# A change to a kernel

A Trainium2 kernel in Tile. Each change is traced through the code before it is run; then its result is given, and at the end why.

## The inputs

From the reference program:

~~~python
D_MODEL = 1024
BATCH = 1
SEQ = 1024
DEPTH = 1
HEAD_DIM = 64
SSM_WIDTH = 3 * D_MODEL // 8
FFT_WIDTH = D_MODEL // 4
ATT_WIDTH = D_MODEL - SSM_WIDTH - FFT_WIDTH
SSM_GROUP = 16
SSM_GROUPS = SSM_WIDTH // SSM_GROUP
SSM_STATE = 64
FFT_HEADS = FFT_WIDTH // HEAD_DIM
N_Q_HEADS = ATT_WIDTH // HEAD_DIM
N_KV_HEADS = 2
GQA_GROUP = N_Q_HEADS // N_KV_HEADS
KV_WIDTH = N_KV_HEADS * HEAD_DIM
IN_WIDTH = SSM_WIDTH + FFT_WIDTH + ATT_WIDTH + 2 * KV_WIDTH
WINDOW = 128
BLOCK = 128
KV_SPAN = 3 * BLOCK
D_FF = ((8 * D_MODEL // 3 + 255) // 256) * 256
DT_MIN = 1e-3
DT_MAX = 1e-1
RMS_EPS = 1e-6
NEG_INF = -1e30
N_ATT_HEADS = 8
ATT_HEAD_DIM = 64
ATT_WIDTH_2 = N_ATT_HEADS * ATT_HEAD_DIM
KV_LATENT = 128
IDX_HEADS = 4
IDX_DIM = 64
TOPK_MAX = 256
Q_BLOCK = 128
N_MLP_GROUPS = 8
MLP_GROUP_DIM = 64
MLP_WIDTH = N_MLP_GROUPS * MLP_GROUP_DIM
CHUNK = 128
MIX_WIDTH = ATT_WIDTH_2 + MLP_WIDTH
D_FF_2 = 2816
DEEPNORM_ALPHA = float((2 * DEPTH) ** 0.25)
LN_EPS = 1e-5
def setup_inputs(seed=0):
    out = dict(first_inputs(seed))
    for name, value in second_inputs(seed + 1).items():
        if name != "x":
            out[name + "_2"] = value
    return out
def setup_inputs(seed=0):
    import zlib
    import numpy as np
    out = dict(_drawn_inputs(seed))
    spreads = {}
    factors = {'lam_re': 6.665, 'kv_norm_g_2': 2.704}
    for name, (base, spread) in spreads.items():
        noise = np.random.default_rng([zlib.crc32(name.encode()), seed]).standard_normal(out[name].shape)
        drawn = base * np.exp(spread * noise) if base else spread * noise
        out[name] = __import__('jax').numpy.asarray(drawn.astype(out[name].dtype))
    for name, factor in factors.items():
        out[name] = (out[name] * factor).astype(out[name].dtype)
    return out
~~~

## The kernel

This version passes the check below. Parts that the changes do not touch are left out, as marked.

~~~python
from contextlib import ExitStack, contextmanager
from functools import partial
import numpy as np
import concourse.bass as bass
import concourse.tile as tile
from concourse import mybir
F32 = mybir.dt.float32
F32R = mybir.dt.float32r
I32 = mybir.dt.int32
AF = mybir.ActivationFunctionType
OP = mybir.AluOpType
AX = mybir.AxisListType.X
S = 1024
D = 1024
KT = 8
NF = 22
FF = 2816
ALPHA = float(2.0 ** 0.25)
LN_EPS = 1e-5
# ... lines 20 to 25 stand in the diff
        self.later = []
        self.slots = {"raw": [], "wh": [], "wl": []}
        self.cst = ctx.enter_context(tc.tile_pool(name="cst", bufs=1))
        self.xt = ctx.enter_context(tc.tile_pool(name="xt", bufs=1))
        self.accp = ctx.enter_context(tc.tile_pool(name="accp", bufs=1))
        self.dram = ctx.enter_context(tc.tile_pool(name="dram", bufs=1, space=bass.MemoryType.DRAM))
        self.psA = ctx.enter_context(tc.tile_pool(name="psA", bufs=2, space=bass.MemoryType.PSUM))
        self.psB = ctx.enter_context(tc.tile_pool(name="psB", bufs=4, space=bass.MemoryType.PSUM))
        self.xh = self.xt.tile([128, KT, S], F32R, name="xh")
        self.xl = self.xt.tile([128, KT, S], F32R, name="xl")
        self.acc = self.accp.tile([128, 8, 1024], F32, name="acc")
        self.ident = self.cst.tile([128, 128], F32, name="ident")
        self.nc.sync.dma_start(out=self.ident, in_=C["ident"])
    @contextmanager
    def weights(self, raws, parts):
        with self.tc.tile_pool(name=f"wp{len(self.slots['raw'])}", bufs=1, reuse_waits="tile", side="right") as wp:
            had = {k: list(v) for k, v in self.slots.items()}
# ... lines 43 to 50 left out
    def bankA(self, shape, dt=F32):
        return self.psA.tile(shape, dt, name="bA", tag="bA")
    def bankB(self, shape, dt=F32):
        return self.psB.tile(shape, dt, name="bB", tag="bB")
    def copy(self, out, in_, scale=None):
        if scale is None:
            self.nc.scalar.activation(out=out, in_=in_, func=AF.Copy)
        else:
            self.nc.scalar.activation(out=out, in_=in_, func=AF.Copy, scale=scale)
    def tt(self, out, a, b, op):
        self.nc.vector.tensor_tensor(out=out, in0=a, in1=b, op=op)
    def ts(self, out, a, s1, op0, s2=None, op1=None):
        if op1 is None:
            self.nc.vector.tensor_scalar(out=out, in0=a, scalar1=s1, scalar2=None, op0=op0)
        else:
            self.nc.vector.tensor_scalar(out=out, in0=a, scalar1=s1, scalar2=s2, op0=op0, op1=op1)
    def stt(self, out, a, s, b, op0, op1):
        self.nc.vector.scalar_tensor_tensor(out=out, in0=a, scalar=s, in1=b, op0=op0, op1=op1)
# ... lines 69 to 71 left out
    def mm3(self, out, wh, wl, xh, xl, start, stop):
        mm = self.nc.tensor.matmul
        mm(out, lhsT=wh, rhs=xh, start=start, stop=False)
        mm(out, lhsT=wh, rhs=xl, start=False, stop=False)
        mm(out, lhsT=wl, rhs=xh, start=False, stop=stop)
    def acc_tile(self, t, n=None):
        a = self.acc[:, t, :]
        return a if n is None else a.rearrange("p (n d) -> p n d", n=n)
    def raw(self, shape):
        return self.slot("raw", shape, F32)
    def load_cols(self, w, c0, n=256, eng=None):
        r = self.raw([128, KT, n])
        (eng or self.nc.sync).dma_start(out=r, in_=w[:, c0:c0 + n].rearrange("(k p) c -> p k c", p=128))
        return r
# ... lines 86 to 89 left out
    def wsplit(self, src, shape):
        h, l = self.parts(shape)
        with self.tc.high_priority():
            self.split(h, l, src)
        return h, l
# ... lines 95 to 98 left out
    def rsqrt(self, pool, v, n, tag, y=None):
# ... lines 100 to 105 left out
        for _ in range(3):
# ... lines 107 to 115 left out
    def down(self, gs, ws, first, after, tiles=range(8)):
        nc, acc = self.nc, self.acc
        for t in tiles:
            tk = slice(t * 128, (t + 1) * 128)
# ... lines 120 to 137 left out
    def ffn(self, up, loads, w2, first, after, cut, early=None):
# ... lines 139 to 141 left out
        for f in range(0, NF, 2):
# ... lines 143 to 145 left out
            if f == 0 and not first:
                u1 = up(f + 1, *r)
# ... lines 148 to 159 left out
            u1 = up(f + 1, *r)
# ... lines 161 to 164 left out
            else:
                ws = None
# ... lines 167 to 179 left out
    def swiglu(self, w1, w3, w2, ln, last, spill=None, early=None):
        tc, nc = self.tc, self.nc
        xh, xl = self.xh, self.xl
        with tc.tile_pool(name="ff", bufs=1, reuse_waits="tile") as pool:
# ... lines 184 to 207 left out
    def ln_rows(self, ln, scale=1.0):
# ... lines 209 to 218 left out
    def ln_tail(self, pool, ln, eps, last, bufs=5):
        nc, acc = self.nc, self.acc
        gb = []
# ... lines 222 to 260 left out
        ps = self.bankB([128, m])
# ... lines 262 to 286 left out
        ps = self.bankB([128, 8])
# ... lines 288 to 319 left out
        ps = self.bankA([128, 2, 512])
# ... lines 321 to 329 left out
        ps = self.bankB([128, 8])
# ... lines 331 to 340 left out
        ps = self.bankB([8, 128])
# ... lines 342 to 347 left out
    def to_xt(self, xs, pair, xh, xl, pool, scale=None, bias=None, n=KT, at=0):
        nc = self.nc
        tk = slice(pair * 256, pair * 256 + 256)
# ... lines 351 to 367 left out
    def ssm_params(self, pool, tp):
        nc, A, tc = self.nc, self.A, self.tc
        tt, ts, stt = self.tt, self.ts, self.stt
        N = 24
# ... lines 372 to 390 left out
        for i, nm in enumerate(("lam_re", "lam_im")):
# ... lines 392 to 395 left out
        for i, nm in enumerate(("b_re", "b_im")):
            dma(out=Braw[:, i], in_=A[nm][0].rearrange("d (g h) p c -> (h p) (d g) c", h=2))
        for i, nm in enumerate(("c_re", "c_im")):
# ... lines 399 to 554 left out
        nc, tt = self.nc, self.tt
# ... lines 556 to 559 left out
        cs, prep = T([128, 2, 8, 128], "cs"), T([128, 2, 8, 128], "RI")
        U, Tz = T([128, 8, 128], "U"), T([128, 8, 128], "T")
# ... lines 562 to 627 left out
        R, I = RI[:, 0], RI[:, 1]
# ... lines 629 to 693 left out
        ps = self.bankA([128, 2, 512])
# ... lines 695 to 700 left out
        def finish():
            self.tt(sg, sg, yT[m], OP.mult)
            self.split(ch[:, m, :], cl[:, m, :], sg)
# ... lines 704 to 715 left out
        ps = self.bankB([128, 2, 2, 64])
# ... lines 717 to 723 left out
        nc, C, tt = self.nc, self.C, self.tt
        cw = self.cw
        tr = []
        for nm in ("dftc", "dfts"):
# ... lines 728 to 769 left out
    def stack(self, a, b, x):
        t, u = slice(0, 64), slice(64, 128)
        self.copy(a[t], x[t])
        self.copy(b[u], x[u])
        self.tt(a[u], x[t], a[t].bitcast(F32), OP.subtract)
        self.tt(b[t], x[u], b[u].bitcast(F32), OP.subtract)
    def window(self, qT, kz, v, ch, cl, pool, tile, glu, fill):
        nc, A, C = self.nc, self.A, self.C
# ... lines 778 to 782 left out
        Ps, sts = {}, {}
        def scores(n, hs):
            kb = kbs[n]
            W = 128 * len(kb)
            off = (kb[0] - n + 1) * 128
            if n not in Ps:
                Ps[n] = tile()
                sts[n] = pool.tile([128, 5, 6], F32, name="st", tag="st", bufs=3)
            for h in hs:
                kv, j = divmod(h, 3)
                ps = self.bankB([128, 384])
                nc.tensor.matmul(ps[:, :W], lhsT=qT[j][:, n * 128:(n + 1) * 128],
                                 rhs=kz[kv][:, kb[0] * 128:kb[0] * 128 + W], start=True, stop=True)
                nc.vector.tensor_tensor_reduce(out=Ps[n][:, h, :W], in0=ps[:, :W], in1=ba[:, h, off:off + W], scale=1.0,
                                               scalar=sink[:, h:h + 1], op0=OP.add, op1=OP.max,
                                               accum_out=sts[n][:, 0, h:h + 1])
# ... lines 799 to 802 left out
        def exps(n, hs):
            if n > 7:
                return
            P, st, W = Ps[n], sts[n], 128 * len(kbs[n])
            for h in hs:
                p = P[:, h, :W]
                nc.scalar.activation(out=p, in_=p, func=AF.Exp, bias=st[:, 1, h:h + 1], accum_out=st[:, 3, h:h + 1])
            if 5 in hs:
                nc.scalar.activation(out=st[:, 2, :], in_=st[:, 2, :], func=AF.Exp)
# ... lines 812 to 824 left out
        low = glu(2)
# ... lines 826 to 831 left out
            def turn(i):
                if i >= len(kb):
                    return
                pt = self.bankA([128, 6, 128])
                for h in range(6):
                    nc.tensor.transpose(pt[:, h, :], P[:, h, i * 128:(i + 1) * 128], self.ident)
                PTs[i] = pool.tile([128, 6, 128], F32, name="PT", tag="PT", bufs=3)
                self.copy(PTs[i], pt)
            def out(i):
                if i >= len(kb):
                    return
                for kv in range(2):
                    r = slice(kv * 64, kv * 64 + 64)
                    nc.tensor.matmul(po[r].rearrange("p j q -> p (j q)"), lhsT=v[:, kb[i], r],
                                     rhs=PTs[i][:, 3 * kv:3 * kv + 3, :].rearrange("p j q -> p (j q)"),
                                     start=i == 0, stop=i == len(kb) - 1)
# ... lines 848 to 875 left out
    def proj(self, unit, xh, xl):
        h, l = unit
        ps = self.bankA([128, 2, 512])
        for half in range(2):
            c = slice(half * 512, half * 512 + 512)
            for k in range(KT):
                self.mm3(ps[:, half, :], h[:, k, :], l[:, k, :], xh[:, k, c], xl[:, k, c], k == 0, k == KT - 1)
        return ps
    def flat(self, ps):
        return ps.rearrange("p a n -> p (a n)")
    def first(self, gs, sh, pool, room):
        nc = self.nc
        xh, xl = self.xh, self.xl
# ... lines 889 to 906 left out
    def mixer1(self):
        tc, nc, A, cst = self.tc, self.nc, self.A, self.cst
        xh, xl = self.xh, self.xl
# ... lines 910 to 912 left out
        W = {}
        with tc.tile_pool(name="py", bufs=1, reuse_waits="tile") as py:
            yT = [py.tile([128, 1024], F32, name=f"yT{b}") for b in range(3)]
            with tc.tile_pool(name="fp", bufs=1, reuse_waits="tile") as fp:
                with tc.tile_pool(name="p1", bufs=1, reuse_waits="tile") as pp:
                    with tc.tile_pool(name="sp", bufs=1, reuse_waits="tile") as sp:
                        with tc.tile_pool(name="n1", bufs=1, reuse_waits="tile") as pool:
# ... lines 920 to 932 left out
                    def unit(r, j):
                        return self.flat(self.proj(self.wsplit(r[:, :, j * 128:(j + 1) * 128], [128, KT, 128]), xh, xl))
# ... lines 935 to 937 left out
                    with tc.tile_pool(name="ssm", bufs=1, reuse_waits="tile") as pool:
# ... lines 939 to 969 left out
                with tc.tile_pool(name="att", bufs=1, reuse_waits="tile") as pool:
# ... lines 971 to 1006 left out
    def first_norm(self, xs, pool, junk=None):
        ss = pool.tile([128, len(xs)], F32, name="ss", tag="ss", bufs=2)
# ... lines 1009 to 1017 left out
    def residual(self, y, gt, x, out, pool, tag, bufs=5, scratch=None):
        ss = pool.tile([128, 1], F32, name="rss", tag=tag + "s", bufs=2)
# ... lines 1020 to 1038 left out
    def mixer1_out(self, W):
        tc, nc, A = self.tc, self.nc, self.A
        ch, cl = self.xh, self.xl
        self.x1d = self.dram.tile([S, D], F32, name="x1d")
        order = (3, 4, 5, 6, 7, 0, 1, 2)
        with tc.tile_pool(name="wo", bufs=1, reuse_waits="tile") as pool:
# ... lines 1045 to 1056 left out
            for t in range(8):
                x = self.acc_tile(t)
                nc.gpsimd.dma_start(out=x, in_=A["x"][0, t * 128:(t + 1) * 128, :])
                tk = slice(t * 128, (t + 1) * 128)
# ... lines 1061 to 1077 left out
    def ffn1(self):
        tc, nc, A = self.tc, self.nc, self.A
        xh, xl, acc = self.xh, self.xl, self.acc
        wu = A["w_up"][0]
        with tc.tile_pool(name="ffc", bufs=1, reuse_waits="tile") as pool:
# ... lines 1083 to 1092 left out
            def conv(u, ps, j, a, e):
                nc.scalar.activation(out=u[:, a:e], in_=ps[:, a:e], func=AF.Identity, scale=cw[:, 44 + j:45 + j],
                                     bias=cw[:, 132 + j:133 + j])
# ... lines 1096 to 1098 left out
            def up(f, rg, rv):
                j = (f % 2) * 128
                gh, gl = self.gparts(pool)
                us, ps, uv = [], [], []
                def mm(i, half):
                    c = slice(half * 512, half * 512 + 512)
                    h, l = us[i]
                    for k in range(KT):
                        self.mm3(ps[i][:, half, :], h[:, k, :], l[:, k, :], xh[:, k, c], xl[:, k, c], k == 0,
                                 k == KT - 1)
# ... lines 1109 to 1145 left out
            def early(f):
                if f == 0:
                    ma.append(pool.tile([128, 1024], F32, name="ma"))
# ... lines 1149 to 1155 left out
            scr = pool.tile([128, 1024], mybir.dt.bfloat16, name="scr")
            def tail(t):
                if t == 0:
                    gt.append(self.raw([128, 1024]))
                    nc.gpsimd.dma_start(out=gt[0], in_=self.gt_row.to_broadcast([128, 1024]))
                x = self.t4(pool, 5)
                nc.gpsimd.dma_start(out=x, in_=self.x1d[t * 128:(t + 1) * 128, :])
                self.residual(acc[:, t, :], gt[0], x, x, pool, "r2", scratch=scr)
                self.copy(acc[:, t, :], x, scale=2.0 * ALPHA)
                pair.append(x)
                if t % 2:
                    xs = pair[-2:]
                    self.later.append((t + LAG, lambda: self.to_xt(xs, t // 2, xh, xl, pool)))
            self.ffn(up, lambda f: (self.load_cols(wu, f * 128), self.load_cols(wu, FF + f * 128)), A["w_down"][0],
                     True, tail, 3, early)
    def mixer2(self):
        tc, nc, A, C = self.tc, self.nc, self.A, self.C
# ... lines 1173 to 1200 stand in the diff
                kw = self.acc_tile(7)
                copy(kw, ps)
# ... lines 1203 to 1303 stand in the diff
        ps = self.bankA([128, 2, 512])
        r = slice(odd * 64, odd * 64 + 64)
        n = 1 + (W > 512)
        L = W // n
        for a in range(n):
            k = slice(a * L, a * L + L)
            mm(ps[:, a, :L], lhsT=q, rhs=kh[:, k], start=True, stop=False)
            mm(ps[:, a, :L], lhsT=q[r], rhs=kl[r, k], start=False, stop=True)
        return ps[:, :n, :L]
    def topk(self, sc, off, caus, c0, count, pool):
        nc = self.nc
        tt, ts, stt = self.tt, self.ts, self.stt
        B = TOPK_ORDER
        sl = {b: sc[:, off[b]:off[b] + (b + 1) * 128] for b in B}
        dg = {b: sc[:, off[b] + b * 128:off[b] + (b + 1) * 128] for b in B}
        keep = caus[:, 2, :]
# ... lines 1320 to 1331 left out
        def flip(i, b):
            if i < 3:
                ts(sl[b], sl[b], sg[:, i:i + 1], OP.mult)
            else:
                self.copy(sl[b], sl[b], scale=sg[:, i:i + 1])
            tt(dg[b], dg[b], keep, OP.min)
        for i, b in enumerate(B):
            flip(i, b)
        lim, ct = sm(), sm()
        v, cand, ok = (sm(6, I32) for _ in range(3))
        tt(lim, R, nt[:, 6:12], OP.mult)
        tt(lim, lim, nt[:, 12:], OP.add)
        nc.vector.memset(v, 0)
        for bit in range(30, -1, -1):
            ts(cand, v, 1 << bit, OP.bitwise_or)
            for i, b in enumerate(B):
                cf = cand.bitcast(F32)[:, i:i + 1]
                if i < 3:
                    count(b, ct[:, i:i + 1], cf, OP.is_lt)
# ... lines 1351 to 1356 stand in the diff
        one, V = self.ones[:, 0:1], v
        for g in range(2):
            cols = slice(3 * g, 3 * g + 3)
            gB, v, ct = B[cols], V[:, cols], sm(3)
            if g:
                lo, hi, ok = (sm(3, I32) for _ in range(3))
                for i, b in enumerate(gB):
                    count(b, ct[:, i:i + 1], v.bitcast(F32)[:, i:i + 1], OP.is_gt)
                tt(ok, ct, R[:, cols], OP.is_ge)
                ts(lo, v, 0xffff, OP.bitwise_and)
                ts(hi, v, 16, OP.logical_shift_right)
                tt(lo, lo, ok, OP.add)
                ts(ok, lo, 16, OP.logical_shift_right)
# ... lines 1370 to 1383 stand in the diff
                nc.vector.tensor_tensor_scan(out=cum[:, :W], data0=one.to_broadcast([128, W]), data1=e[:, :W],
                                             initial=0.0, op0=OP.mult, op1=OP.add)
# ... lines 1386 to 1391 stand in the diff
        wsT, tri, br = wx[:, 0:8], wx[:, 8], wx[0:8, 9]
        g, b = gb[:, :512], gb[:, 512:]
        wr = wr.rearrange("p (g t) -> p g t", g=8)
        nc.gpsimd.dma_start(out=wr, in_=A["gmlp_ws_2"][0].rearrange("g t s -> t g s"))
        nc.gpsimd.dma_start(out=br, in_=A["gmlp_bs_2"][0])
        nc.gpsimd.dma_start(out=tri, in_=C["tri"])
        ps = self.bankA([128, 8, 128])
        for i in range(8):
            nc.tensor.transpose(ps[:, i, :], wr[:, i, :], self.ident)
        self.tt(wsT, ps, tri[:, None, :].to_broadcast([128, 8, 128]), OP.mult)
        bs = pool.tile([128, 8], F32, name="bs")
        ps = self.bankB([128, 8])
# ... lines 1404 to 1514 stand in the diff
        w = A["w_out_2"][0]
        with tc.tile_pool(name="wo2", bufs=1, reuse_waits="tile") as pool:
            W = []
            for k in range(0, KT, 2):
                r = self.load_rows(w, k * 128)
                for i in range(2):
                    if k + i < 4:
                        W.append(self.wsplit(r[:, i, :], [128, 1024]))
                    else:
                        h = pool.tile([128, 1024], F32R, name=f"oh{k + i}")
                        l = pool.tile([128, 1024], F32R, name=f"ol{k + i}")
                        self.split(h, l, r[:, i, :])
                        W.append((h, l))
            stats = self.stats
            g1, b1 = self.ln_rows(("ln1_g_2", "ln1_b_2"), ALPHA)
            tail = self.ln_tail(pool, ("ln2_g_2", "ln2_b_2"), LN_EPS, False, 4)
            for t in range(8):
                tk = slice(t * 128, (t + 1) * 128)
                nc.sync.dma_start(out=acc[:, t, :], in_=self.x2d[tk, :])
                ps = self.bankA([128, 2, 512])
# ... lines 1535 to 1547 left out
    def run(self):
        with self.weights(2, 2):
            W = self.mixer1()
# ... lines 1551 to 1553 left out
    def rest(self):
        A = self.A
# ... lines 1556 to 1569 left out
def constants():
# ... lines 1571 to 1586 left out
    caus = np.zeros((128, 3, 128), f)
# ... lines 1588 to 1607 left out
def kernel(**inputs):
# ... lines 1609 to 1613 left out
    A = {n: nc.dram_tensor("in_" + n, a.shape, F32, kind="ExternalInput").ap() for n, a in arrays.items()}
    C = {n: nc.dram_tensor("const_" + n, a.shape, F32, kind="ExternalInput").ap() for n, a in consts.items()}
# ... lines 1616 to 1623 left out
~~~

## The check

Each version is built for the chip and then run in the instruction-level simulator with its race detector on. The run must end, and the outputs must be finite and agree with the reference within bounds. A version can fail by a data race, a semaphore race, a deadlock, NaN or inf, wrong values, a read of memory that it has not written, or a refusal by the build. The simulator fills memory that was never written with NaN and refuses most reads of bytes that still belong to an earlier tile. Tile gives a tile its slot at its first write; tiles of one tag take their slots in the order in which the code first writes them, while other ready work may be reordered; a deadlock over slots is found when the kernel is built.

## Change 1, to the kernel above

~~~diff
--- before.py
+++ after.py
@@ -20,6 +20,7 @@
 RMS_EPS = 1e-6
 LAG = 2
 TOPK_ORDER = [7, 3, 2, 6, 5, 4]
+SPARSE_ORDER = [0, 1, 2, 3, 7, 4, 5, 6]
 class Kern:
     def __init__(self, tc, A, C, out, ctx):
         self.tc, self.nc, self.A, self.C, self.out = tc, tc.nc, A, C, out
@@ -1173,28 +1174,47 @@
         xh, xl, acc, ident = self.xh, self.xl, self.acc, self.ident
         w = A["w_in_2"][0]
         tt, ts, stt, copy = self.tt, self.ts, self.stt, self.copy
+        mm, tp = nc.tensor.matmul, nc.tensor.transpose
         off = {}
         n = 0
         for b in range(2, 8):
             off[b] = n
             n += (b + 1) * 128
+        E = mybir.EngineType
         with tc.tile_pool(name="p2", bufs=1, reuse_waits="tile") as p2:
             cc = self.raw([128, 2048])
             cn, cT = cc[:, :1024].rearrange("p (t c) -> p t c", t=8), cc[:, 1024:]
             uk, uv = cc[:, :512], cc[:, 512:1024]
             wi = p2.tile([128, 8, 4], F32, name="wi")
-            with tc.tile_pool(name="p3", bufs=1, reuse_waits="tile") as p3:
+            with tc.tile_pool(name="p3", bufs=1, reuse_waits="tile") as p3, \
+                    tc.manual_schedule(engines={E.PE, E.DVE, E.Activation}):
                 sc = p3.tile([128, n], F32, name="sc")
                 caus = p3.tile([128, 3, 128], F32, name="caus")
                 nc.gpsimd.dma_start(out=caus, in_=C["caus"])
-                def unit(r):
-                    return self.flat(self.proj(self.wsplit(r, [128, KT, 128]), xh, xl))
+                junk = p3.tile([128, 1024], mybir.dt.bfloat16, name="junk")
+                c0 = p3.tile([128, 6], F32, name="c0")
+                kvg = p2.tile([128, 128], F32, name="kvg")
+                nc.gpsimd.dma_start(out=kvg, in_=A["kv_norm_g_2"].to_broadcast([128, 128]))
+                def cut(r):
+                    return self.wsplit(r, [128, KT, 128])
+                def proj(u):
+                    return self.flat(self.proj(u, xh, xl))
+                def turned(x):
+                    ps = self.bankA([128, 8, 128])
+                    for t in range(8):
+                        tp(ps[:, t, :], x[:, t * 128:(t + 1) * 128], ident)
+                    return ps
+                def count(b, out, v, op):
+                    nc.vector.tensor_scalar(out=junk[:, :(b + 1) * 128], in0=sc[:, off[b]:off[b] + (b + 1) * 128],
+                                            scalar1=v, scalar2=None, op0=op, op1=OP.add, accum_out=out)
                 r = self.load_cols(w, 896, 68)
                 h, l = self.parts([128, KT, 128])
                 nc.gpsimd.memset(h[:, :, 68:].bitcast(F32), 0.0)
                 nc.gpsimd.memset(l[:, :, 68:].bitcast(F32), 0.0)
                 self.split(h[:, :, :68], l[:, :, :68], r)
-                ps = self.flat(self.proj((h, l), xh, xl))
+                r = self.load_cols(w, 640, 256)
+                u = cut(r[:, :, 0:128])
+                ps = proj((h, l))
                 kh, kl = self.parts([128, 1024])
                 kd = ps[0:64]
                 copy(kh[0:64], kd)
@@ -1203,101 +1223,186 @@
                 nc.vector.tensor_copy(out=kh[64:128], in_=kh[0:64])
                 for i in range(2):
                     tt(kl[i * 64:i * 64 + 64], kd, kh[0:64].bitcast(F32), OP.subtract)
-                ps = self.bankA([128, 8, 128])
-                for t in range(8):
-                    nc.tensor.transpose(ps[:, t, :], kw[:, t * 128:(t + 1) * 128], ident)
+                iq = p3.tile([128, 4, 1024], F32R, name="iq", tag="q")
+                u1 = cut(r[:, :, 128:256])
+                ps = proj(u)
+                self.stack(iq[:, 0, :], iq[:, 1, :], ps)
+                lat = self.load_cols(w, 512, 128)
+                u = cut(lat)
+                ps = turned(kw)
                 copy(wi, ps[:, :, 64:68], scale=0.5)
-                r = self.load_cols(w, 640, 256)
-                iq = p3.tile([128, 4, 1024], F32R, name="iq", tag="q")
-                for j in range(2):
-                    self.stack(iq[:, 2 * j, :], iq[:, 2 * j + 1, :], unit(r[:, :, j * 128:(j + 1) * 128]))
-                junk = p3.tile([128, 1024], mybir.dt.bfloat16, name="junk")
-                c0 = p3.tile([128, 6], F32, name="c0")
-                def count(b, out, v, op):
-                    nc.vector.tensor_scalar(out=junk[:, :(b + 1) * 128], in0=sc[:, off[b]:off[b] + (b + 1) * 128],
-                                            scalar1=v, scalar2=None, op0=op, op1=OP.add, accum_out=out)
-                for b in range(2, 8):
+                ps = proj(u1)
+                self.stack(iq[:, 2, :], iq[:, 3, :], ps)
+                def index(b, hd):
                     W = (b + 1) * 128
                     s = sc[:, off[b]:off[b] + W]
-                    n = 1 + (W > 512)
-                    for hd in range(4):
-                        ps = self.products(iq[:, hd, b * 128:(b + 1) * 128], hd % 2, kh, kl, W)
-                        rl = p3.tile([128, 1024], F32, name="rl", tag="rl", bufs=2)
-                        nc.scalar.activation(out=rl[:, :W].rearrange("p (a n) -> p a n", a=n), in_=ps, func=AF.Relu,
-                                             scale=0.125)
-                        if hd == 0:
-                            ts(s, rl[:, :W], wi[:, b, 0:1], OP.mult)
+                    ps = self.products(iq[:, hd, b * 128:(b + 1) * 128], hd % 2, kh, kl, W)
+                    rl = p3.tile([128, 1024], F32, name="rl", tag="rl", bufs=2)
+                    nc.scalar.activation(out=rl[:, :W].rearrange("p (a n) -> p a n", a=1 + (W > 512)), in_=ps,
+                                         func=AF.Relu, scale=0.125)
+                    if hd == 0:
+                        ts(s, rl[:, :W], wi[:, b, 0:1], OP.mult)
+                    else:
+                        stt(s, rl[:, :W], wi[:, b, hd:hd + 1], s, OP.mult, OP.add)
+                    if hd == 3:
+                        tt(s[:, b * 128:], s[:, b * 128:], caus[:, 2, :], OP.min)
+                        i = TOPK_ORDER.index(b)
+                        count(b, c0[:, i:i + 1], 0.0, OP.is_ge)
+                def latent():
+                    ct = self.acc_tile(6)
+                    for a in range(2):
+                        c = slice(a * 512, a * 512 + 512)
+                        ps = self.bankB([128, 512])
+                        for k in range(KT):
+                            self.mm3(ps, u[0][:, k, :], u[1][:, k, :], xh[:, k, c], xl[:, k, c], k == 0, k == KT - 1)
+                            if k % 4 == 3:
+                                if k == 7:
+                                    copy(ct[:, c], ps)
+                                yield
+                    ps = turned(ct)
+                    copy(cn, ps)
+                    sq = self.acc_tile(5, 8)
+                    nc.gpsimd.tensor_tensor(out=sq, in0=cn, in1=cn, op=OP.mult)
+                    yield
+                    ss = p2.tile([128, 8], F32, name="css")
+                    nc.vector.tensor_reduce(out=ss, in_=sq, op=OP.add, axis=AX)
+                    ts(ss, ss, 1.0 / 128, OP.mult, LN_EPS, OP.add)
+                    rr = self.rsqrt(p2, ss, 8, "c")
+                    for x in (rr[:, :, None], kvg[:, None, :]):
+                        nc.gpsimd.tensor_tensor(out=cn, in0=cn, in1=x.to_broadcast([128, 8, 128]), op=OP.mult)
+                    yield
+                    ps = turned(cn.rearrange("p t c -> p (t c)"))
+                    copy(cT, ps.rearrange("p a b -> p (a b)"))
+                    for o, nm in ((uk, "w_uk_2"), (uv, "w_uv_2")):
+                        nc.gpsimd.dma_start(out=o.rearrange("c (h d) -> c h d", h=8),
+                                            in_=A[nm][0].rearrange("h c d -> c h d"))
+                    yield
+                zr, zw = {}, {}
+                def zload(q):
+                    zr[q] = self.load_cols(w, 964 + 256 * q, 256)
+                    zw[q] = []
+                def zcut(q):
+                    i = len(zw[q])
+                    zw[q].append(self.wsplit(zr[q][:, 4 * i:4 * i + 4, :], [128, 4, 256]))
+                def zt(q, t):
+                    tk = slice(t * 128, (t + 1) * 128)
+                    ps = self.bankB([128, 256])
+                    for k in range(KT):
+                        hh, ll = (x[:, k % 4, :] for x in zw[q][k // 4])
+                        self.mm3(ps, xh[:, k, tk], xl[:, k, tk], hh, ll, k == 0, k == KT - 1)
+                    nc.scalar.activation(out=acc[:, t, q * 256:(q + 1) * 256], in_=ps, func=AF.Gelu_apprx_tanh)
+                zload(2)
+                lat = latent()
+                S = [(b, hd) for hh in (0, 2) for b in (7, 6, 5, 4, 3, 2) for hd in (hh, hh + 1)]
+                fill = {3: lat, 7: lat, 11: lat, 15: lat, 19: 0, 22: 1}
+                for i, (b, hd) in enumerate(S):
+                    index(b, hd)
+                    if i == 10:
+                        zcut(2)
+                    if i == 14:
+                        zcut(2)
+                    f = fill.get(i)
+                    if f is not None:
+                        if f is lat:
+                            next(lat)
                         else:
-                            stt(s, rl[:, :W], wi[:, b, hd:hd + 1], s, OP.mult, OP.add)
-                    tt(s[:, b * 128:], s[:, b * 128:], caus[:, 2, :], OP.min)
-                    i = TOPK_ORDER.index(b)
-                    count(b, c0[:, i:i + 1], 0.0, OP.is_ge)
-                ct = self.acc_tile(6)
-                copy(ct, unit(self.load_cols(w, 512, 128)))
-                ps = self.bankA([128, 8, 128])
-                for t in range(8):
-                    nc.tensor.transpose(ps[:, t, :], ct[:, t * 128:(t + 1) * 128], ident)
-                kvg = p2.tile([128, 128], F32, name="kvg")
-                nc.gpsimd.dma_start(out=kvg, in_=A["kv_norm_g_2"].to_broadcast([128, 128]))
-                copy(cn, ps)
-                sq = self.acc_tile(5, 8)
-                tt(sq, cn, cn, OP.mult)
-                ss = p2.tile([128, 8], F32, name="css")
-                nc.vector.tensor_reduce(out=ss, in_=sq, op=OP.add, axis=AX)
-                ts(ss, ss, 1.0 / 128, OP.mult, LN_EPS, OP.add)
-                rr = self.rsqrt(p2, ss, 8, "c")
-                tt(cn, cn, rr[:, :, None].to_broadcast([128, 8, 128]), OP.mult)
-                tt(cn, cn, kvg[:, None, :].to_broadcast([128, 8, 128]), OP.mult)
-                ps = self.bankA([128, 8, 128])
-                for t in range(8):
-                    nc.tensor.transpose(ps[:, t, :], cn[:, t, :], ident)
-                copy(cT, ps.rearrange("p a b -> p (a b)"))
-                for o, nm in ((uk, "w_uk_2"), (uv, "w_uv_2")):
-                    nc.gpsimd.dma_start(out=o.rearrange("c (h d) -> c h d", h=8), in_=A[nm][0].rearrange("h c d -> c h d"))
+                            zt(2, f)
                 gb = p3.tile([128, 1024], F32, name="ggb", tag="rl", bufs=2)
                 for i, nm in enumerate(("gmlp_ln_g_2", "gmlp_ln_b_2")):
                     nc.gpsimd.dma_start(out=gb[:, 512 * i:512 * i + 512], in_=A[nm].to_broadcast([128, 512]))
-                masks = self.topk(sc, off, caus, c0, count, p3)
-                next(masks)
-                wr = self.raw([128, 1024])
-                for q in (2, 3, 0, 1):
-                    r = self.load_cols(w, 964 + 256 * q, 256)
-                    ws = [self.wsplit(r[:, 4 * i:4 * i + 4, :], [128, 4, 256]) for i in range(2)]
-                    for t in range(8):
-                        tk = slice(t * 128, (t + 1) * 128)
-                        ps = self.bankB([128, 256])
+                topk = self.topk(sc, off, caus, c0, count, p3)
+                next(topk)
+                gm = self.gmlp(p3, kw, gb)
+                next(gm)
+                Q = []
+                qr, qu = {}, {}
+                def qload(i):
+                    qr[i] = self.load_cols(w, 256 * i, 256)
+                def qcut(j):
+                    qu[j] = cut(qr[j // 2][:, :, j % 2 * 128:j % 2 * 128 + 128])
+                def queries(j):
+                    if not Q:
+                        Q.append(p3.tile([128, 4, 1024], F32, name="Q", tag="q"))
+                    h, l = qu[j]
+                    for a in range(2):
+                        c = slice(a * 512, a * 512 + 512)
+                        ps = self.bankB([128, 512])
                         for k in range(KT):
-                            hh, ll = ws[k // 4][0][:, k % 4, :], ws[k // 4][1][:, k % 4, :]
-                            self.mm3(ps, xh[:, k, tk], xl[:, k, tk], hh, ll, k == 0, k == KT - 1)
-                        nc.scalar.activation(out=acc[:, t, q * 256:(q + 1) * 256], in_=ps, func=AF.Gelu_apprx_tanh)
-                    if q == 3:
-                        spatial = self.gmlp(p3, wr, gb)
-                        next(spatial)
-                next(spatial)
-                Q = p3.tile([128, 4, 1024], F32, name="Q", tag="q")
-                for j2 in range(2):
-                    r = self.load_cols(w, 256 * j2, 256)
-                    for j in range(2):
-                        copy(Q[:, 2 * j2 + j, :], unit(r[:, :, j * 128:(j + 1) * 128]), scale=0.125)
-                K = []
+                            self.mm3(ps, h[:, k, :], l[:, k, :], xh[:, k, c], xl[:, k, c], k == 0, k == KT - 1)
+                            if k == 7:
+                                copy(Q[0][:, j, c], ps, scale=0.125)
+                            if k % 4 == 3:
+                                yield
+                steps = []
+                def do(f, *a):
+                    steps.append(partial(f, *a))
+                def chunk(f, *a):
+                    do(f, *a)
+                    steps.append(None)
+                order = [(2, t) for t in range(2, 8)] + [(q, t) for q in (3, 0, 1) for t in range(8)]
+                nxt = {2: 3, 3: 0, 0: 1}
+                for q, t in order:
+                    if q in nxt:
+                        if t == 2:
+                            do(zload, nxt[q])
+                        if t in (4, 6):
+                            do(zcut, nxt[q])
+                    else:
+                        if t == 1:
+                            do(qload, 0)
+                        if t in (4, 6):
+                            do(qcut, t // 2 - 2)
+                    chunk(zt, q, t)
+                    if (q, t) in ((2, 3), (2, 6), (3, 1)):
+                        do(next, lat)
+                    if q == 0 and t < 4 or q == 3 and t == 7:
+                        do(next, gm)
+                for _ in range(4):
+                    chunk(next, gm)
                 for j in range(4):
+                    g = queries(j)
+                    for i in range(4):
+                        if j == 0 and i == 1:
+                            do(qload, 1)
+                        if j and j < 3 and i == 1:
+                            do(qcut, j + 1)
+                        chunk(next, g)
+                PACE = 0.78
+                n = done = 0
+                for s in steps:
+                    if s:
+                        s()
+                        continue
+                    n += 1
+                    while done < min(31, int(n * PACE)):
+                        next(topk)
+                        done += 1
+                while done < 31:
+                    next(topk)
+                    done += 1
+                K, v = [], [self.raw([128, 4, 512]) for _ in range(2)]
+                v = [v[m // 4][:, m % 4, :] for m in range(8)]
+                def keys(j):
                     ps = self.bankA([128, 2, 512])
                     for a in range(2):
-                        nc.tensor.matmul(ps[:, a, :], lhsT=uk[:, j * 128:(j + 1) * 128], rhs=cT[:, a * 512:a * 512 + 512],
-                                         start=True, stop=True)
+                        mm(ps[:, a, :], lhsT=uk[:, j * 128:(j + 1) * 128], rhs=cT[:, a * 512:a * 512 + 512],
+                           start=True, stop=True)
                     ab = self.parts([128, 1024])
                     self.stack(*ab, self.flat(ps))
                     K.extend(ab)
-                v = [self.raw([128, 4, 512]) for _ in range(2)]
-                v = [v[m // 4][:, m % 4, :] for m in range(8)]
-                for m in range(8):
+                def values(m):
                     ps = self.bankB([128, 512])
-                    nc.tensor.matmul(ps, lhsT=cT[:, m * 128:(m + 1) * 128], rhs=uv, start=True, stop=True)
+                    mm(ps, lhsT=cT[:, m * 128:(m + 1) * 128], rhs=uv, start=True, stop=True)
                     copy(v[m], ps)
-                next(spatial, None)
-                for _ in masks:
+                sp = self.sparse(sc, off, caus, Q[0], K, v, topk, p3)
+                for m in range(4):
+                    next(topk)
+                    keys(m)
+                    next(gm)
+                    values(2 * m)
+                    values(2 * m + 1)
+                for _ in sp:
                     pass
-                self.sparse(sc, off, caus, Q, K, v, p3)
         self.mixer2_out()
     def products(self, q, odd, kh, kl, W):
         mm = self.nc.tensor.matmul
@@ -1351,6 +1456,7 @@
                 else:
                     nc.scalar.activation(out=junk2[:, :(b + 1) * 128], in_=sl[b], func=AF.Sign, scale=-1.0, bias=cf,
                                          accum_out=ct[:, i:i + 1])
+            yield
             tt(ok, ct, lim, OP.is_le)
             stt(v, ok, bit, v, OP.logical_shift_left, OP.bitwise_or)
         yield
@@ -1370,14 +1476,14 @@
                 tt(hi, hi, ok, OP.add)
                 ts(lo, lo, 0xffff, OP.bitwise_and)
                 stt(v, hi, 16, lo, OP.logical_shift_left, OP.bitwise_or)
+                yield
             vf, c1 = sm(3), sm(3)
             tt(vf, v.bitcast(F32), sg[:, cols], OP.mult)
-            for i, b in enumerate(gB):
+            for i, b in reversed(list(enumerate(gB))):
+                W = (b + 1) * 128
                 flip(3 * g + i, b)
                 count(b, ct[:, i:i + 1], vf[:, i:i + 1], OP.is_gt)
-            ts(c1, ct, -1.0, OP.mult, 256.0, OP.add)
-            for i, b in enumerate(gB):
-                W = (b + 1) * 128
+                ts(c1[:, i:i + 1], ct[:, i:i + 1], -1.0, OP.mult, 256.0, OP.add)
                 e = pool.tile([128, 1024], F32, name="tke", tag="rl", bufs=2)
                 cum = pool.tile([128, 1024], F32, name="tkc", tag="rl", bufs=2)
                 ts(e[:, :W], sl[b], vf[:, i:i + 1], OP.is_equal)
@@ -1386,6 +1492,8 @@
                 stt(e[:, :W], cum[:, :W], c1[:, i:i + 1], e[:, :W], OP.is_le, OP.mult)
                 stt(sl[b], sl[b], vf[:, i:i + 1], e[:, :W], OP.is_gt, OP.add)
                 nc.scalar.activation(out=sl[b], in_=sl[b], func=AF.Copy, scale=1e30, bias=-1e30)
+                yield
+        yield
     def gmlp(self, pool, wr, gb):
         nc, A, C, acc = self.nc, self.A, self.C, self.acc
         wx = pool.tile([128, 10, 128], F32, name="wx", tag="q")
@@ -1404,111 +1512,146 @@
         nc.tensor.transpose(ps, br, self.ident[:8, :8])
         self.copy(bs, ps)
         mv = pool.tile([128, 8, 2], F32, name="gmv")
+        v = pool.tile([128, 8], F32, name="gv")
+        yield
         for t in range(8):
             st = pool.tile([128, 6], F32, name="gst", tag="gst", bufs=2)
             nc.vector.bn_stats(out=st, in_=acc[:, t, 512:])
             nc.vector.bn_aggr(out=mv[:, t, :], in_=st)
-        v = pool.tile([128, 8], F32, name="gv")
+            if t == 3:
+                yield
         self.ts(v, mv[:, :, 1], LN_EPS, OP.add)
         r = self.rsqrt(pool, v, 8, "g")
+        yield
         for t in range(8):
             x = acc[:, t, 512:]
             self.ts(x, x, mv[:, t, 0:1], OP.subtract, r[:, t:t + 1], OP.mult)
             nc.gpsimd.tensor_tensor(out=x, in0=x, in1=g, op=OP.mult)
             nc.gpsimd.tensor_tensor(out=x, in0=x, in1=b, op=OP.add)
-        yield
+            if t in (2, 5, 7):
+                yield
         for i in range(8):
             ps = self.bankB([128, 8, 64])
             c = slice(i * 64, i * 64 + 64)
             nc.tensor.matmul(ps, lhsT=wsT[:, i, :], rhs=acc[:, :, 512 + i * 64:576 + i * 64], start=True, stop=True)
             self.stt(acc[:, :, c], ps, bs[:, i:i + 1], acc[:, :, c], OP.add, OP.mult)
-        yield
+            if i % 2:
+                yield
         for p in range(4):
             self.to_xt([acc[:, 2 * p, :], acc[:, 2 * p + 1, :]], p, self.xh, self.xl, None, n=4, at=4)
-    def sparse(self, sc, off, caus, Q, K, v, pool):
+            yield
+    def sparse(self, sc, off, caus, Q, K, v, fill, pool):
         nc, xh, xl, copy = self.nc, self.xh, self.xl, self.copy
         mm = nc.tensor.matmul
-        U = [(b, hh) for b in [0, 1] + TOPK_ORDER for hh in range(2)]
-        top, low = slice(0, 64), slice(64, 128)
-        sts = {}
+        U = [(b, j) for b in SPARSE_ORDER for j in range(4)]
+        half = (slice(0, 64), slice(64, 128))
+        ql, sts, rcs, pos = {}, {}, {}, {}
         def prep(b, hh):
             js, tk = slice(2 * hh, 2 * hh + 2), slice(b * 128, (b + 1) * 128)
-            e, o = xh[:, js, tk], xl[:, js, tk]
-            for x, r in ((e, top), (o, low)):
-                for d in (top, low):
-                    nc.vector.tensor_copy(out=x[d], in_=Q[r, js, tk])
-            ql = pool.tile([128, 2, 128], F32R, name="ql", tag="ql", bufs=2)
-            for x, r in ((e, top), (o, low)):
-                self.tt(ql[r], Q[r, js, tk], x[r].bitcast(F32), OP.subtract)
-            return ql
-        def scores(b, hh, ql):
+            ql[b, hh] = l = pool.tile([128, 2, 128], F32R, name="ql", tag="ql", bufs=2)
+            for x, r in zip((xh[:, js, tk], xl[:, js, tk]), half):
+                for d in half:
+                    nc.gpsimd.tensor_copy(out=x[d], in_=Q[r, js, tk])
+                nc.gpsimd.tensor_tensor(out=l[r], in0=Q[r, js, tk], in1=x[r].bitcast(F32), op=OP.subtract)
+        def score(u, o):
+            if u >= len(U):
+                return
+            b, j = U[u]
+            hd = 2 * j + o
             W = (b + 1) * 128
             n = 1 + (W > 512)
             L = W // n
+            r = half[o]
+            if not o:
+                sts[u] = pool.tile([128, 4, 2], F32, name="sst", tag="sst", bufs=4)
+            st = sts[u][:, :, o:o + 1]
+            ps = self.bankA([128, 2, 512])
+            for a in range(n):
+                k = slice(a * L, a * L + L)
+                mm(ps[:, a, :L], lhsT=(xh, xl)[o][:, j, b * 128:(b + 1) * 128], rhs=K[hd][:, k], start=True, stop=False)
+                mm(ps[:, a, :L], lhsT=ql[b, j // 2][r, j % 2, :], rhs=K[hd][r, k], start=False, stop=True)
+            if b < 2:
+                bias = caus[:, 1 - b:2, :].rearrange("p a b -> p (a b)")
+            else:
+                bias = sc[:, off[b]:off[b] + W]
+            p = self.acc_tile(hd)[:, :W]
+            nc.vector.tensor_tensor_reduce(out=p.rearrange("p (a n) -> p a n", a=n), in0=ps[:, :n, :L],
+                                           in1=bias.rearrange("p (a n) -> p a n", a=n), scale=1.0, scalar=-3.0e38,
+                                           op0=OP.add, op1=OP.max, accum_out=st[:, 0])
+            self.ts(st[:, 1], st[:, 0], -1.0, OP.mult)
+            nc.scalar.activation(out=p, in_=p, func=AF.Exp, bias=st[:, 1], accum_out=st[:, 2])
+        def sums(u):
+            if u >= len(U):
+                return
+            st = sts[u]
+            nc.vector.reciprocal(out=st[:, 3, :], in_=st[:, 2, :])
+            rcs[u] = pool.tile([128, 2, 64], F32, name="rc", tag="rc", bufs=4)
+            nc.gpsimd.tensor_copy(out=rcs[u], in_=st[:, 3, :, None].to_broadcast([128, 2, 64]))
+        steps = [(u, m) for u, (b, j) in enumerate(U) for m in range(0, b + 1, 2)]
+        PT = {}
+        def turn(s):
+            if s >= len(steps):
+                return
+            u, m = steps[s]
+            b, j = U[u]
+            n = min(2, b + 1 - m)
+            pt = self.bankB([128, 2, 2, 128])
+            for i in range(n):
+                for o in range(2):
+                    nc.tensor.transpose(pt[:, i, o, :], self.acc_tile(2 * j + o)[:, (m + i) * 128:(m + i + 1) * 128],
+                                        self.ident)
+            if s % 2 == 0:
+                PT[s // 2] = pool.tile([128, 2, 2, 2, 128], F32, name="PT", tag="rl", bufs=2)
+            d = PT[s // 2][:, s % 2, :n]
+            if s % 4 == 3:
+                nc.vector.tensor_copy(out=d, in_=pt[:, :n])
+            else:
+                copy(d, pt[:, :n])
+        def out(s):
+            u, m = steps[s]
+            b, j = U[u]
+            if not m:
+                pos[u] = self.bankB([128, 512])
+            for i in range(min(2, b + 1 - m)):
+                for o in range(2):
+                    hd = 2 * j + o
+                    mm(pos[u][half[o], :128], lhsT=v[m + i][:, hd * 64:hd * 64 + 64], rhs=PT[s // 2][:, s % 2, i, o, :],
+                       start=m + i == 0, stop=m + i == b)
+        def finish(u):
+            b, j = U[u]
             tk = slice(b * 128, (b + 1) * 128)
-            st = sts[b, hh] = pool.tile([128, 4, 4], F32, name="sst", tag="sst", bufs=3)
-            for i in range(4):
-                hd = 4 * hh + i
-                j, o = divmod(hd, 2)
-                r = (top, low)[o]
-                ps = self.bankA([128, 2, 512])
-                for a in range(n):
-                    k = slice(a * L, a * L + L)
-                    mm(ps[:, a, :L], lhsT=(xh, xl)[o][:, j, tk], rhs=K[hd][:, k], start=True, stop=False)
-                    mm(ps[:, a, :L], lhsT=ql[r, j - 2 * hh, :], rhs=K[hd][r, k], start=False, stop=True)
-                if b < 2:
-                    bias = caus[:, 1 - b:2, :].rearrange("p a b -> p (a b)")
-                else:
-                    bias = sc[:, off[b]:off[b] + W]
-                nc.vector.tensor_tensor_reduce(out=self.acc_tile(hd)[:, :W].rearrange("p (a n) -> p a n", a=n),
-                                               in0=ps[:, :n, :L], in1=bias.rearrange("p (a n) -> p a n", a=n), scale=1.0,
-                                               scalar=-3.0e38, op0=OP.add, op1=OP.max, accum_out=st[:, 0, i:i + 1])
-                yield
-            self.ts(st[:, 1, :], st[:, 0, :], -1.0, OP.mult)
-            yield
-        def exps(b, hh):
-            st = sts[b, hh]
-            for i in range(4):
-                p = self.acc_tile(4 * hh + i)[:, :(b + 1) * 128]
-                nc.scalar.activation(out=p, in_=p, func=AF.Exp, bias=st[:, 1, i:i + 1], accum_out=st[:, 2, i:i + 1])
-            nc.vector.reciprocal(out=st[:, 3, :], in_=st[:, 2, :])
-            rc = pool.tile([128, 2, 2, 64], F32, name="rc", tag="rc", bufs=1)
-            nc.gpsimd.tensor_copy(out=rc, in_=st[:, 3, :].rearrange("p (j i) -> p j i", j=2)[:, :, :, None]
-                                  .to_broadcast([128, 2, 2, 64]))
-            return rc
-        def out(b, hh, rc):
-            tk = slice(b * 128, (b + 1) * 128)
-            po = [self.bankB([128, 128]) for _ in range(2)]
-            for m in range(b + 1):
-                pt = self.bankB([128, 4, 128])
-                for i in range(4):
-                    nc.tensor.transpose(pt[:, i, :], self.acc_tile(4 * hh + i)[:, m * 128:(m + 1) * 128], self.ident)
-                if m % 2 == 0:
-                    PTs = pool.tile([128, 2, 4, 128], F32, name="PT", tag="rl", bufs=2)
-                PT = PTs[:, m % 2]
-                copy(PT, pt)
-                for i in range(4):
-                    hd = 4 * hh + i
-                    mm(po[i // 2][(top, low)[i % 2]], lhsT=v[m][:, hd * 64:hd * 64 + 64], rhs=PT[:, i, :], start=m == 0,
-                       stop=m == b)
-                yield
-            rt = self.bankB([128, 2, 128])
-            for j in range(2):
-                nc.tensor.transpose(rt[:, j, :], rc[:, j].rearrange("p v d -> p (v d)"), self.ident)
-            rb = pool.tile([128, 2, 128], F32, name="rb", tag="rb", bufs=2)
-            nc.vector.tensor_copy(out=rb, in_=rt)
-            for j in range(2):
-                self.tt(rb[:, j, :], po[j], rb[:, j, :], OP.mult)
-            d = xh[:, 2 * hh:2 * hh + 2, tk]
-            copy(d, rb)
-            self.tt(xl[:, 2 * hh:2 * hh + 2, tk], rb, d.bitcast(F32), OP.subtract)
-            yield
-        for b, hh in U:
-            ql = prep(b, hh)
-            for _ in scores(b, hh, ql):
-                pass
-            for _ in out(b, hh, exps(b, hh)):
-                pass
+            po = pos[u]
+            nc.tensor.transpose(po[:, 128:256], rcs[u].rearrange("p v d -> p (v d)"), self.ident)
+            rb = pool.tile([128, 128], F32, name="rb", tag="rb", bufs=2)
+            nc.vector.tensor_copy(out=rb, in_=po[:, 128:256])
+            self.tt(rb, po[:, :128], rb, OP.mult)
+            copy(xh[:, j, tk], rb)
+            self.tt(xl[:, j, tk], rb, xh[:, j, tk].bitcast(F32), OP.subtract)
+        prep(SPARSE_ORDER[0], 0)
+        prep(SPARSE_ORDER[0], 1)
+        yield
+        for u in range(2):
+            for o in range(2):
+                score(u, o)
+            sums(u)
+        turn(0)
+        turn(1)
+        for s, (u, m) in enumerate(steps):
+            b, j = U[u]
+            if not m and j % 2 == 0 and u + 4 < len(U):
+                nb, nj = U[u + 4]
+                prep(nb, nj // 2)
+            if not m:
+                score(u + 2, 0)
+            turn(s + 2)
+            if m == b // 4 * 2:
+                score(u + 2, 1)
+                sums(u + 2)
+            out(s)
+            if m + 2 > b:
+                finish(u)
+                if u % 4 == 1:
+                    next(fill, None)
     def mixer2_out(self):
         tc, nc, A = self.tc, self.nc, self.A
         xh, xl, acc = self.xh, self.xl, self.acc
~~~

### Trace

1. The diff, hunk by hunk.
   - `SPARSE_ORDER` is a new constant.
   - `mixer2` enters `tc.manual_schedule(engines={E.PE, E.DVE, E.Activation})`. It interleaves index scores, `latent()`, `zt`, `queries`, `gm` and `topk`. It touches `acc`, tags "q" and "rl", the raw and parts slots, bankA and bankB.
   - `topk` gains yields: one per bit, one after the loop (already there), one after the `g` update, one per block, and one at the end. Blocks run in reverse, with `c1` per column.
   - `gmlp` gains yields, and `gv` moves up.
   - `sparse` is rebuilt around units `(b, j)` and `steps` of two key blocks. "PT" is `[128, 2, 2, 2, 128]` in tag "rl", bufs=2. "sst" and "rc" have 4 slots. `fill` is `topk`.

2. Does the count of `next(topk)` match the yields? One call after creation stops at bit 30 (yield 1). The `PACE` loop and its tail make 31 more, giving 32 in all: 31 bit yields and the yield after the loop. The four calls in `for m in range(4)` reach blocks 2, 3 and 7 of group 0 (`B[0:3]` = 7, 3, 2, reversed), then the group 1 update. The masks left for `fill` are 4, 5, 6 and the end. They run at u = 1, 5, 9 and 13. Block 4 is first scored around u = 18. The counts and the mask order close.

3. Does `gm` match? Its yields are: setup; t==3; after rsqrt; t = 2, 5, 7; four in the matmul loop; four in `to_xt`. Calls: one at creation, one at (3,7), four at q==0, four chunks, four in the keys loop. That makes 14 of 14. The (3,7) call reads `acc[:, 0:4, 512:]`, which `zt(2, ...)` and `zt(3, ...)` have written. The matmuls come after q = 0 and 1 are complete. This closes.

4. Tag "q": `iq` is last read by `index` at i = 23. `wx` is first written in `next(gm)` after that. `Q` is first written by `queries(0)`, after the matmuls that read `wsT`. One slot suffices in this order.

5. Parts: `K.extend(ab)` holds four pairs in the passing code, so at least four pairs exist. At i = 14 the live ones are `kh/kl`, the latent `u` and two halves of `zw[2]`: four. At (1,6) they are `zw[1]` twice and `qu[0]`, `qu[1]`: four. This fits, though the slot code itself is left out.

6. Is the scratch in `acc` free while it is used? `latent` yields four times in its loop, taken at i = 3, 7, 11, 15. The fifth `next(lat)`, after `zt(2, 3)`, writes `sq = self.acc_tile(5, 8)`, all 1024 columns of `acc[:, 5, :]`. The sixth, after `zt(2, 6)`, runs `tensor_reduce(out=ss, in_=sq, ...)`. Between them `zt(2, 5)` writes `acc[:, 5, 512:768]` with GELU values. Those columns are `sq` groups 4 and 5. `ss[:, 4:6]` therefore sums GELU outputs instead of squares, and the norm of token tiles 4 and 5 is wrong. The dependences follow the traced order, so no race results: a value fault, met at run time.

7. `sparse`, first trips. For b = 0 and 1 there is one step per unit, so s = u for s = 0..7. The prologue does `score(0, *)`, `score(1, *)`, `turn(0)`, `turn(1)`. At s = 0 the order is `score(2, 0)`, `turn(2)`, then, since `m == b // 4 * 2` is 0 == 0, `score(2, 1)`. `turn(2)` transposes `acc_tile(4)` and `acc_tile(5)`, but `acc_tile(5)` receives its scores only in `score(2, 1)`, which is emitted after it. The odd head is read before its write and holds older finite `acc` data. At b = 2, two steps per unit make `turn(s + 2)` refer to u + 1, which is already scored. So this second value fault is confined to the units reached through one-step trips.

8. Tag "rl" in `sparse`, two slots. First writes in code order: `PT[0]` in `turn(0)`; `PT[1]` in `turn(2)` at s = 0, with its second half in `turn(3)` at s = 1. Then at s = 1, `finish(1)` has u % 4 == 1 and `next(fill, None)` runs block 4 of `topk`, which first-writes `tke` and `tkc`, both `tag="rl", bufs=2`. Afterwards `turn(4)` first-writes `PT[2]`.

9. Which slots do these get? `tke` takes that of `PT[0]`, whose readers `out(0)` and `out(1)` are already issued. `tkc` needs that of `PT[1]`. Its readers are `out(2)` at s = 2 and `out(3)` at s = 3, both later in the code. So the scan `nc.vector.tensor_tensor_scan(out=cum[:, :W], ...)` on DVE must wait for `out(3)` on PE.

10. Can PE reach `out(3)`? At s = 2 its order is `score(4, 0)`, `turn(4)`, `score(4, 1)`, `out(2)`. The matmuls of `score(4, 0)` can run with a bankA slot. Then `turn(4)` transposes `acc_tile(0)`. That tile is written by the `tensor_tensor_reduce` of `score(4, 0)` on DVE and the `Exp` after it on ACT. That reduce stands behind the scan of step 9 in DVE's code order. PE waits for DVE, and DVE's scan waits for PE.

11. Could the scheduler move the reduce ahead of the scan? `score(4, 0)` with b = 1 takes its bias from `caus`, so data would permit it. The block is under `manual_schedule` naming PE, DVE and Activation, whose visible purpose is to hold code order on those three engines. The Trainium skill's PSUM page states that VectorE's queue is strict FIFO, so once that order is emitted the reduce cannot pass the waiting scan. PE pulls only weight loads forward, as the TensorE page says; matmuls stay in program order, and a transpose is a matmul. The cycle is therefore closed under code order.

12. Would the cycle vanish if step 7 were absent? PE would still issue `score(4, *)` before `out(2)` and `score(5, *)` before `out(3)`. That is four bankA tiles against two slots, each released by a DVE reduce behind the scan. The cycle stands in that case too.

13. Other operands. The GpSimd operations in `prep` read `Q`, `xh` and `xl`, all in SBUF. `rcs` reads `st` in SBUF. `cn` and `sq` are SBUF. No GpSimd operand is in PSUM. `pos[u]` takes accumulations in columns 0:128 on two partition halves, then a transpose into 128:256 after the stops, so nothing still accumulating is cleared. This closes.

14. Weighing. Steps 6 and 7 give finite wrong values on every schedule that runs. Steps 8 to 12 give a slot cycle at the first `fill` call, found when the kernel is built and so met before any value is computed. It rests on `manual_schedule` keeping code order, which its use here indicates but no line defines. The forecast is a deadlock over the "rl" slots, with wrong values as the next possibility.

Verdict before the run: it deadlocks (chance of passing: 4 in 100).

### Result

The version deadlocked.

~~~text
DeadlockException: Deadlock detected!
Tile raw_16633 (needed by I-16634, InstDMACopy from kernel.py::89) is waiting for a slot of tag 'raw' (without tag= or offset=, a tile's tag is its name) of pool 'wp2' (bufs=1); all of that tag's slots are held by raw_14723.
Tile raw_16643 (needed by I-16644, InstDMACopy from kernel.py::89) is waiting for a slot of tag 'raw' (without tag= or offset=, a tile's tag is its name) of pool 'wp0' (bufs=2); all of that tag's slots are held by raw_14724, raw_16623.
Tile wh_16625 (needed by I-16627, InstActivation from kernel.py::58) is waiting for a slot of tag 'wh' (without tag= or offset=, a tile's tag is its name) of pool 'wp0' (bufs=2); all of that tag's slots are held by wh_14743, wh_14867.
Tile wh_16629 (needed by I-16631, InstActivation from kernel.py::58) is waiting for a slot of tag 'wh' (without tag= or offset=, a tile's tag is its name) of pool 'wp2' (bufs=2); all of that tag's slots are held by wh_14783, wh_14823.
Tile ql_15098 (needed by I-15101, InstTensorTensor from kernel.py::1555) is waiting for a slot of tag 'ql' (without tag= or offset=, a tile's tag is its name) of pool 'p3' (bufs=2); all of that tag's slots are held by ql_14948, ql_15028.
Tile tkc_15022 (needed by I-15024, InstTensorScalarPtr from kernel.py::1490) is waiting for a slot of tag 'rl' of pool 'p3' (bufs=2); all of that tag's slots are held by PT_14965, tke_15021.
If the tiles on a line above must be live at the same time, raise bufs= for their tag or give some of them another tag.
  line 1760, in kernel: with tile.TileContext(nc) as tc:
~~~

## Trying a fix

Steps 8 to 10 found this cycle: `tkc_15022` waits in tag `rl`, held by `PT_14965` and `tke_15021`. Group 1 needs scratch outside `rl`; the finished accumulator tiles 2 and 3 supply it without new space. The value faults of steps 6 and 7 are mended too.

~~~diff
--- before.py
+++ after.py
@@ -1262,5 +1262,5 @@
                     ps = turned(ct)
                     copy(cn, ps)
-                    sq = self.acc_tile(5, 8)
+                    sq = self.acc_tile(7, 8)
                     nc.gpsimd.tensor_tensor(out=sq, in0=cn, in1=cn, op=OP.mult)
                     yield
@@ -1485,6 +1485,9 @@
                 count(b, ct[:, i:i + 1], vf[:, i:i + 1], OP.is_gt)
                 ts(c1[:, i:i + 1], ct[:, i:i + 1], -1.0, OP.mult, 256.0, OP.add)
-                e = pool.tile([128, 1024], F32, name="tke", tag="rl", bufs=2)
-                cum = pool.tile([128, 1024], F32, name="tkc", tag="rl", bufs=2)
+                if g:
+                    e, cum = self.acc_tile(2), self.acc_tile(3)
+                else:
+                    e = pool.tile([128, 1024], F32, name="tke", tag="rl", bufs=2)
+                    cum = pool.tile([128, 1024], F32, name="tkc", tag="rl", bufs=2)
                 ts(e[:, :W], sl[b], vf[:, i:i + 1], OP.is_equal)
                 nc.vector.tensor_tensor_scan(out=cum[:, :W], data0=one.to_broadcast([128, W]), data1=e[:, :W],
@@ -1644,6 +1647,9 @@
             if not m:
                 score(u + 2, 0)
+            if b < 2:
+                score(u + 2, 1)
+                sums(u + 2)
             turn(s + 2)
-            if m == b // 4 * 2:
+            if b >= 2 and m == b // 4 * 2:
                 score(u + 2, 1)
                 sums(u + 2)
~~~

The fills that build masks come after units 1, 5 and 9. Scores then reach `u + 2`, so tiles 0 to 3 are idle and the next write is to tile 0. Tile 7 is free for `sq` until `zt(2, 7)`, and one-step units are scored before `turn`. No space is added. Left-out slot code, or a further value fault that the deadlock hid, remains the risk; a pass is likely. Chance of passing: 82 in 100.

The patched version deadlocked.

~~~text
DeadlockException: Deadlock detected!
Tile raw_17637 (needed by I-17638, InstDMACopy from kernel.py::85) is waiting for a slot of tag 'raw' (without tag= or offset=, a tile's tag is its name) of pool 'wp2' (bufs=1); all of that tag's slots are held by raw_17377.
Tile bA_17905 (needed by I-17906, InstMatmult from kernel.py::75) is waiting for a slot of tag 'bA' (without tag= or offset=, a tile's tag is its name) of pool 'psA' (bufs=2); all of that tag's slots are held by bA_17651, bA_17705.
Tile raw_18017 (needed by I-18018, InstDMACopy from kernel.py::89) is waiting for a slot of tag 'raw' (without tag= or offset=, a tile's tag is its name) of pool 'wp0' (bufs=2); all of that tag's slots are held by raw_17639, raw_18013.
If the tiles on a line above must be live at the same time, raise bufs= for their tag or give some of them another tag.
[cut]
~~~

### A second try, on top of the first

The first fault is gone, and one it hid now shows: no line names `rl`, and all ids lie past `sparse`. `raw_17637` (`wp2`) waits for `raw_17377`, `raw_18017` (`wp0`) for `raw_17639` and `raw_18013`, `bA_17905` for `bA_17651` and `bA_17705`; the message is cut. The left-out `slot` likely rotates over three `raw` places, `wp2` having one. `mixer2` formerly asked 13 times; now `wr` is `kw`, leaving 12. The parts stay at 21. So every later tile shifts by one place, likely putting a long-lived one into `wp2`. A thirteenth request must follow `v`: before it, `v` likely falls into `wp0` beside `cc`. Group 1's scratch starts after `v` and can use it, replacing tiles 2 and 3 of `acc`.

~~~diff
--- before.py
+++ after.py
@@ -1466,4 +1466,5 @@
             gB, v, ct = B[cols], V[:, cols], sm(3)
             if g:
+                spare = self.raw([128, 2048])
                 lo, hi, ok = (sm(3, I32) for _ in range(3))
                 for i, b in enumerate(gB):
@@ -1486,5 +1487,5 @@
                 ts(c1[:, i:i + 1], ct[:, i:i + 1], -1.0, OP.mult, 256.0, OP.add)
                 if g:
-                    e, cum = self.acc_tile(2), self.acc_tile(3)
+                    e, cum = spare[:, :1024], spare[:, 1024:]
                 else:
                     e = pool.tile([128, 1024], F32, name="tke", tag="rl", bufs=2)
~~~

Thirteen requests again give `mixer2_out` and later code their former places. The new tile has the size of `cc`. It is first written in the fill after unit 1, when `keys` and `values` have read `cc` for the last time, and is done after unit 9, so its slot is available. The rotation rests on left-out lines, and values have not yet been checked in any run; those are the main risks. Chance of passing: 72 in 100.

The patched version passed the check.

The run confirms the two patches together; nothing ran on a chip. They cure the slot cycle, and the masks of group 1 are still built in the fills between units. The scratch holds a raw slot until unit 9. The rotation is a guess at left-out lines, and no run tested either value hunk alone. "must follow `v`" is too strong: no other position was tried. "every later tile shifts" can hold for raw tiles only. A separate tag for the scratch might also break the first cycle.

## Why change 1 failed

The rule, taken from message and code: a slot is free only once the tile that holds it has had its last use, here its last reader. Here, with code order kept under `manual_schedule`, that reader depends on work queued behind the waiter. Before the change `for _ in masks` ran the mask generator to its end before `sparse` was called, so its scratch was never first written between a `PT` tile and that tile's readers.

The second deadlock has another rule. If raw tiles are handed out by rotation over pools of unequal size, as is likely, the number of earlier requests decides where each later one lands, even in code that the change does not touch. A tile that lives long then must not be given a slot that a later tile needs before the last reader of the first can run. The old `wr = self.raw([128, 1024])` kept the count. One more request, with the scratch in `acc` dropped, was all that the second patch changed, and the run passed, which supports this reading without proving it.

On a chip. The build stops while the instructions are being ordered, so no program exists and nothing reaches a chip.

The trace in hindsight. The forecast was right about the deadlock. Steps 8 to 10 decided it.

Step 11 guessed that `manual_schedule` keeps code order; the deadlock supports that. Step 5 rested on left-out slot code; the message's 'wh' counts, two in 'wp0' and two in 'wp2', bear out its four pairs. That step counted the parts, while the trace nowhere counted the raw requests, and so it did not foresee the second deadlock.

The value faults of steps 6 and 7 stand in the printed code, but no run reached them unmended. The patched version has neither: `sq` lies in `acc_tile(7, 8)`, which `zt(2, 7)` writes only after the reduce, and for `b < 2` both heads are scored before `turn(s + 2)` reads them. Step 12's case was not run.

To carry over. When a generator is interleaved into another loop under a hand-kept order, list the tiles of each shared tag live at the call. Then check that the last reader of the tile to be displaced is issued before the new first write, or does not depend on work queued behind it. Where a shared helper hands out the slots, also compare the number of requests before and after the change.
